# A change to a kernel

A Trainium2 kernel in Tile. Each change is traced through the code before it is run; then its result is given, and at the end why.

## The inputs

From the reference program:

~~~python
D_MODEL = 1024
BATCH = 1
SEQ = 1024
DEPTH = 1
ATT_HEADS = 8
ATT_KV_HEADS = 2
ATT_HEAD_DIM = 64
ATT_GROUP = ATT_HEADS // ATT_KV_HEADS
WINDOW = 128
ATT_BLOCK = 128
RET_HEADS = 4
RET_KEY_DIM = 128
RET_VAL_DIM = 256
RET_CHUNK = 128
D_FF = -(-8 * D_MODEL // (3 * 256)) * 256
EPS = 1e-6
ATT_Q_W = ATT_HEADS * ATT_HEAD_DIM
ATT_KV_W = ATT_KV_HEADS * ATT_HEAD_DIM
RET_QK_W = RET_HEADS * RET_KEY_DIM
RET_V_W = RET_HEADS * RET_VAL_DIM
IN_WIDTHS = (ATT_Q_W, ATT_KV_W, ATT_KV_W, RET_QK_W, RET_QK_W, RET_V_W, RET_V_W, D_MODEL, D_MODEL)
D_IN = sum(IN_WIDTHS)
kernel_name = "hybrid_swa_sink_alibi_retention_gated_swiglu"
_drawn_inputs = setup_inputs
def setup_inputs(seed: int = 0) -> dict:
    key = jax.random.key(seed)
    ks = jax.random.split(key, 16)
    f32 = jnp.float32
    def w(k, shape, fan_in):
        return jax.random.normal(k, shape, f32) * (fan_in ** -0.5)
    return {
        "x": jax.random.normal(ks[0], (BATCH, SEQ, D_MODEL), f32),
        "norm_mix": 1.0 + 0.02 * jax.random.normal(ks[1], (DEPTH, D_MODEL), f32),
        "w_in": w(ks[2], (DEPTH, D_MODEL, D_IN), D_MODEL),
        "att_sinks": 0.5 * jax.random.normal(ks[3], (DEPTH, ATT_HEADS), f32),
        "ret_gn_gain": 1.0 + 0.02 * jax.random.normal(ks[4], (DEPTH, RET_V_W), f32),
        "w_att_o": w(ks[5], (DEPTH, ATT_Q_W, D_MODEL), ATT_Q_W),
        "w_ret_o": w(ks[6], (DEPTH, RET_V_W, D_MODEL), RET_V_W),
        "w_out": w(ks[7], (DEPTH, D_MODEL, D_MODEL), D_MODEL),
        "norm_ffn": 1.0 + 0.02 * jax.random.normal(ks[8], (DEPTH, D_MODEL), f32),
        "w_gate": w(ks[9], (DEPTH, D_MODEL, D_FF), D_MODEL),
        "w_up": w(ks[10], (DEPTH, D_MODEL, D_FF), D_MODEL),
        "w_down": w(ks[11], (DEPTH, D_FF, D_MODEL), D_FF),
        "final_norm": 1.0 + 0.02 * jax.random.normal(ks[12], (D_MODEL,), f32),
    }
def setup_inputs(seed=0):
    import zlib
    import numpy as np
    out = dict(_drawn_inputs(seed))
    spreads = {}
    factors = {'norm_mix': 3.416,
     'att_sinks': 35.392,
     'ret_gn_gain': 8.0,
     'norm_ffn': 12.333,
     'final_norm': 8.352}
    for name, (base, spread) in spreads.items():
        noise = np.random.default_rng([zlib.crc32(name.encode()), seed]).standard_normal(out[name].shape)
        drawn = base * np.exp(spread * noise) if base else spread * noise
        out[name] = __import__('jax').numpy.asarray(drawn.astype(out[name].dtype))
    for name, factor in factors.items():
        out[name] = (out[name] * factor).astype(out[name].dtype)
    return out
~~~

## The kernel

This version passes the check below. Parts that the changes do not touch are left out, as marked.

~~~python
from contextlib import ExitStack
import numpy as np
import concourse.bass as bass
import concourse.tile as tile
from concourse import mybir
from concourse.masks import make_identity
from concourse._compat import with_exitstack
F32 = mybir.dt.float32
F32R = mybir.dt.float32r
AF = mybir.ActivationFunctionType
ALU = mybir.AluOpType
P = 128
S = 1024
D = 1024
FF = 2816
KD = D // P
NH = 2
HT = S // NH
NB = S // P
NF = FF // P
EPS = 1e-6
@with_exitstack
def trunk(ctx, tc, xT, gmix, gffn, ggn, gfin, sinks, w_in, w_rv, w_att_o, w_ret_o, w_out,
# ... lines 24 to 26 left out
    U_AK, U_AV, U_AQ, U_GR, U_GA, U_RQ, U_RK, U_RG = 0, 1, 2, 6, 14, 22, 26, 30
    const = ctx.enter_context(tc.tile_pool(name="const", bufs=1))
    sm = ctx.enter_context(tc.tile_pool(name="sm", bufs=3))
    up = ctx.enter_context(tc.tile_pool(name="up", bufs=NSLOT))
    wst = ExitStack()
    wp = wst.enter_context(tc.tile_pool(name="wp", bufs=4))
    dr = ctx.enter_context(tc.tile_pool(name="dr", bufs=1, space=bass.MemoryType.DRAM))
    pj = ctx.enter_context(tc.tile_pool(name="pj", bufs=4, space=bass.MemoryType.PSUM))
    pa = ctx.enter_context(tc.tile_pool(name="pa", bufs=4, space=bass.MemoryType.PSUM))
    def ut(name, dt=F32):
        return up.tile([P, HT], dt, tag="u", name=name)
    def bank(name):
        return pj.tile([P, 512], F32, tag="pj", name=name)
    def abank(name):
        return pa.tile([P, 512], F32, tag="pa", name=name)
    def cload(src, name, pool=None, dt=F32):
        t = (pool or const).tile(list(src.shape), dt, name=name)
        nc.gpsimd.dma_start(t, src)
        return t
    gmix_s = const.tile([P, KD], F32, name="gmix_s")
    nc.scalar.dma_start(gmix_s, gmix)
    ident = const.tile([P, P], F32, name="ident")
    make_identity(nc, ident)
    ones = const.tile([P, 1], F32, name="ones")
    nc.gpsimd.memset(ones, 1.0)
    mhalf = const.tile([P, 4], F32, name="mhalf")
    nc.gpsimd.memset(mhalf, -0.5)
    d_m1 = dr.tile([KD, NH, P, HT], F32, name="d_m1")
    d_gr = dr.tile([KD, NH, P, HT], F32, name="d_gr")
    d_on = dr.tile([KD, NH, P, HT], F32, name="d_on")
    d_x2 = dr.tile([KD, NH, P, HT], F32, name="d_x2")
    d_X = dr.tile([7, NF // 2, P, HT], F32, name="d_X")
    d_M = dr.tile([7, KD // 2, P, HT], F32, name="d_M")
    d_WS = dr.tile([KD // 2, 4, P, KD // 2 * P], F32, name="d_WS")
    d_S = dr.tile([2, KD // 2, P, NF // 2 * P], F32, name="d_S")
    def low(out, raw, hi, eng=None):
        (eng or nc.vector).tensor_tensor(out=out, in0=raw, in1=hi.bitcast(F32), op=ALU.subtract)
    def split(raw, hi, lo, eng=None):
        nc.scalar.copy(out=hi, in_=raw)
        low(lo, raw, hi, eng)
    def wpart(w, a, b=1024, eng=None):
        hi, lo, raw, src = w
        c = slice(a, min(b, src.shape[1]))
        nc.sync.dma_start(raw[:, c], src[:, c])
        split(raw[:, c], hi[:, c], lo[:, c], eng)
    def wload(src, name, defer=False):
        if len(src.shape) == 3:
            src = src.rearrange("p k c -> p (k c)")
        n = src.shape[1]
        raw = wp.tile([P, 1024], F32, tag="raw", name=name + "_r", bufs=2)
        hi = wp.tile([P, 1024], F32R, tag="whi", name=name + "_h")
        lo = wp.tile([P, 1024], F32R, tag="wlo", name=name + "_l")
        w = hi, lo, raw, src
        if not defer:
            wpart(w, 0)
        return w
    def mm3(ps, wh, wl, xh, xl, start, stop):
        nc.tensor.matmul(ps, lhsT=wh, rhs=xh, start=start, stop=False)
        nc.tensor.matmul(ps, lhsT=wh, rhs=xl, start=False, stop=False)
        nc.tensor.matmul(ps, lhsT=wl, rhs=xh, start=False, stop=stop)
    def proj_half(w, X, half, nk, name):
        wh, wl = w[:2]
        ps = bank(name)
        for k in range(nk):
            c = slice(k * P, (k + 1) * P)
            xh, xl = X[k][half]
            mm3(ps, wh[:, c], wl[:, c], xh, xl, k == 0, k == nk - 1)
        return ps
    def gained(src, g, name):
        hi = ut(name + "_h", F32R)
        lo = ut(name + "_l", F32R)
        nc.scalar.activation(hi, src, AF.Copy, scale=g)
        nc.vector.scalar_tensor_tensor(out=lo, in0=src, scalar=g, in1=hi.bitcast(F32), op0=ALU.mult, op1=ALU.subtract)
        return hi, lo
    def square_acc(acc, src, first, name):
        if first:
            nc.scalar.activation(acc, src, AF.Square)
        else:
            sq = ut(name)[:, :src.shape[1]]
            nc.scalar.activation(sq, src, AF.Square)
            nc.gpsimd.tensor_tensor(out=acc, in0=acc, in1=sq, op=ALU.add)
    between = []
    def tick():
        if between:
            between.pop(0)()
    def rstd_mms(accs, n, name, bank=bank):
        pss = bank(name + "_s")
        return pss, [lambda t=t, a=a, acc=acc: nc.tensor.matmul(
            pss[:, t:t + 1], lhsT=acc[:, t * P:(t + 1) * P], rhs=ones, start=a == 0, stop=a == len(accs) - 1,
            skip_group_check=True) for t in range(n // P) for a, acc in enumerate(accs)]
    def rstd_sum(accs, n, name, r=None, bank=bank):
        pss, mms = rstd_mms(accs, n, name, bank)
        for f in mms:
            f()
        return rstd_end(pss, n, name, r)
    def rstd_end(pss, n, name, r=None):
        nb = n // P
        if r is None:
            r = sm.tile([P, 4], F32, tag="rstd", name=name + "_r")[:, :nb]
        nc.vector.tensor_scalar(out=r, in0=pss[:, :nb], scalar1=1.0 / D, scalar2=EPS, op0=ALU.mult, op1=ALU.add)
        nc.gpsimd.tensor_tensor(out=r, in0=r, in1=mhalf[:, :nb], op=ALU.pow)
        return r
    def rstd_bcast(r, n, name, bank=bank):
        nb = n // P
        psb = bank(name + "_b")
        for t in range(nb):
            nc.tensor.matmul(psb[:, t * P:(t + 1) * P], lhsT=r[:, t:t + 1].broadcast_to([P, P]), rhs=ident,
                             start=True, stop=True)
        return psb[:, :n]
    xv = xT.rearrange("(k p) (h c) -> k h p c", p=P, h=NH)
    ov = outT.rearrange("(k p) c -> k p c", p=P)
    wz = const.tile([P, 256], mybir.dt.bfloat16, name="wz")
# ... lines 139 to 143 left out
    bc1 = [wp.tile([P, HT], F32, name=f"bc1{a}", bufs=1) for a in range(NH)]
    rn = const.tile([P, NB], F32, name="rn")
# ... lines 146 to 150 left out
    def xload(k, half):
        t = ut(f"x{k}{half}")
        lastx[0] = nc.sync.dma_start(t, xv[k, half])
        xs[k][half] = t
        hT[k][half] = gained(t, gmix_s[:, k:k + 1], f"z{k}{half}")
    def kv_step(ps, w, k, half):
        c = slice(k * P, (k + 1) * P)
        xh, xl = hT[k][half]
        mm3(ps, w[0][:, c], w[1][:, c], xh, xl, k == 0, k == KD - 1)
    W = {}
# ... lines 161 to 163 left out
    for half in range(NH):
# ... lines 165 to 185 left out
        if half == 1:
# ... lines 187 to 189 left out
            region.close()
        acc = ut(f"ssq{half}")
        for k in range(KD):
            square_acc(acc, xs[k][half], k == 0, f"sq{k}{half}")
        accs.append(acc)
    gffn_s = cload(gffn, "gffn_s")
    ggn_s = cload(ggn, "ggn_s")
# ... lines 197 to 199 left out
    def times_rstd(out, ps, half, scale=None):
        if scale is None:
            nc.vector.tensor_tensor(out=out, in0=ps, in1=bc1[half], op=ALU.mult)
        else:
            nc.vector.scalar_tensor_tensor(out=out, in0=ps, scalar=scale, in1=bc1[half], op0=ALU.mult, op1=ALU.mult)
    SG = {}
    def store(dst, t):
        nc.scalar.dma_start(dst, t)
    def ga_chunk(b, half):
        if half == 0:
            W["ga", b] = wload(w_in[U_GA + b], f"wga{b}")
        pg = proj_half(W["ga", b], hT, half, KD, f"ga_p{b}{half}")
        sg = ut(f"sga{b}{half}")
        times_rstd(sg, pg, half)
        nc.scalar.activation(sg, sg, AF.Sigmoid)
        SG[b, half] = sg
    with tc.tile_pool(name="kp", bufs=1) as kp:
        mask_s = cload(c_mask, "mask_s", kp, mybir.dt.int32)
        mT_s = cload(c_mT, "mT_s", kp)
        KH = [kp.tile([P, S], F32R, name=f"KH{g}") for g in range(2)]
        KL = [kp.tile([P, S], F32R, name=f"KL{g}") for g in range(2)]
        vT = []
        def kv_evac(half):
            hs = slice(half * HT, (half + 1) * HT)
            for g in range(2):
                r = slice(64 * g, 64 * g + 64)
                kd = ut(f"kd{g}{half}")
                ro = slice(64 * (1 - g), 64 * (1 - g) + 64)
                nc.vector.tensor_tensor(out=kd[r], in0=pk_[half][r], in1=bc1[half][r], op=ALU.mult)
                nc.scalar.copy(out=kd[ro], in_=kd[r])
                split(kd, KH[g][:, hs], KL[g][:, hs])
            t = ut(f"avT{half}")
            times_rstd(t, pv_[half], half)
            return t
        def v_prep(t, half):
            ps = abank(f"vn_p{half}")
            for b in range(4):
                nc.tensor.transpose(ps[:, b * P:(b + 1) * P], t[:, b * P:(b + 1) * P], ident)
            vh = ut(f"vh{half}", F32R)
            vl = ut(f"vl{half}", F32R)
            split(ps, vh, vl)
            vT.append((vh, vl))
        Q = {}
        B = {}
        att = [[None, None] for _ in range(4)]
        def q_mm(i, half):
            if half == 0:
                if i > 0:
                    W["q", i] = wload(w_in[U_AQ + i], f"waq{i}")
                B[i] = ut(f"bias{i}")
                nc.sync.dma_start(B[i][:, :256], c_bias[i])
                nc.sync.dma_start(B[i][:, 256:], c_bias0[i])
            return proj_half(W["q", i], hT, half, KD, f"aq_p{i}{half}")
        def q_evac(i, half, ps):
            t = ut(f"q{i}{half}")
            times_rstd(t, ps, half, 0.125)
            q = []
            for g in range(2):
                a = slice(64 * g, 64 * g + 64)
                o = slice(64 * (1 - g), 64 * (1 - g) + 64)
                qq = ut(f"Q{i}{half}{g}", F32R)
                nc.scalar.copy(out=qq[a], in_=t[a])
                low(qq[o], t[a], qq[a])
                q.append(qq)
            Q[i, half] = q
        def q_chunk(i, half):
            q_evac(i, half, q_mm(i, half))
        def spill_chunk(dst, unit, b, half, name):
            if half == 0:
                W[name, b] = wload(w_in[unit + b], f"w{name}{b}")
            ps = proj_half(W[name, b], hT, half, KD, f"{name}_p{b}{half}")
            t = ut(f"{name}{b}{half}")
            times_rstd(t, ps, half)
            store(dst[b, half], t)
        U = {}
        def s1(i, half, n2):
            if n2 == 0:
                U[i, half] = [sm.tile([P, 8], F32, tag=tg, name=f"{tg}{i}{half}") for tg in ("mx", "sums")] + [[]]
# ... lines 278 to 280 left out
            for m in range(2):
                nn = 2 * n2 + m
                n = 4 * half + nn
                ps = abank(f"sc{i}{n}")
                lo = P if n == 0 else 0
                for g in range(2):
                    ks = slice((n - 1) * P + lo, (n + 1) * P)
                    o = ps[:, g * 256 + lo:(g + 1) * 256]
                    lq = q[g][:, nn * P:(nn + 1) * P]
                    nc.tensor.matmul(o, lhsT=lq, rhs=KH[g][:, ks], start=True, stop=False)
# ... lines 291 to 293 left out
                s3 = sv.rearrange("p (g j) -> p g j", g=2)
                nc.scalar.copy(out=s3, in_=pv[:, :, 1, :])
                if n > 0:
                    nc.vector.copy_predicated(s3, mask_s.rearrange("p (g j) -> p g j", g=2), pv[:, :, 0, :])
                bt = B[i][:, 256:] if n == 0 else B[i][:, :256]
                for g in range(2):
                    c = slice(g * P, (g + 1) * P)
                    nc.vector.tensor_tensor_reduce(
                        out=sv[:, c], in0=sv[:, c], in1=bt[:, c], scale=1.0,
                        scalar=sink_s[:, 4 * g + i:4 * g + i + 1], op0=ALU.add, op1=ALU.max,
                        accum_out=mx[:, 2 * nn + g:2 * nn + g + 1])
            sts.append(st)
            js = slice(4 * n2, 4 * n2 + 4)
            nm = sm.tile([P, 4], F32, tag="nm", name=f"nm{i}{half}{n2}")
            es = sm.tile([P, 4], F32, tag="es", name=f"es{i}{half}{n2}")
# ... lines 309 to 324 left out
        PM = {}
        def s2(i, half, n2):
# ... lines 327 to 331 left out
            for d in range(2):
                t = ut(f"pm{i}{half}{n2}{d}")
                nc.vector.tensor_tensor(out=t.rearrange("p (c i) -> p c i", c=4),
                                        in0=pt.rearrange("p (c i) -> p c i", c=4),
                                        in1=mT_s[:, d:d + 1, :].broadcast_to([P, 4, P]), op=ALU.mult)
                hi = ut(f"pmh{i}{half}{n2}{d}", F32R)
                lo = ut(f"pml{i}{half}{n2}{d}", F32R)
                split(t, hi, lo)
                pair.append((hi, lo))
            PM[i, half, n2] = pair
        def s3(i, half, n2):
# ... lines 343 to 358 left out
            for g in range(2):
                r = slice(64 * g, 64 * g + 64)
                oh = ah[r, cs].rearrange("p (n i) -> p n i", n=2)
                ol = al[r, cs].rearrange("p (n i) -> p n i", n=2)
                split(pv[r, :, g, :], oh, ol)
        fills = []
        for i in range(4):
# ... lines 366 to 369 left out
        def fill(n=1):
            for _ in range(n):
                fills.pop(0)()
        def bc_store(half, r):
            nc.scalar.copy(out=bc1[half], in_=rstd_bcast(r, HT, f"rs1{half}", abank))
        bc_store(0, rr[0])
        pq = q_mm(0, 0)
# ... lines 377 to 385 left out
        units = [(i, h, n2) for i in range(4) for h in range(NH) for n2 in range(2)]
        for u in range(len(units) + 2):
            if u < len(units):
                s1(*units[u])
            if u == 0:
                fill()
                v_prep(vt0, 0)
            if u == 2:
                v_prep(vt1, 1)
            if 0 <= u - 1 < len(units):
                fill()
                s2(*units[u - 1])
            if u == 0 or (0 <= u - 2 < len(units)):
                if u % 2 == 0:
                    fill()
            if 0 <= u - 2 < len(units):
                s3(*units[u - 2])
        NGA = 8 - len(fills)
    rp = wst.enter_context(tc.tile_pool(name="rp", bufs=1))
    dt_s = cload(c_dt, "dt_s", rp)
    dq_s = cload(c_dq, "dq_s", rp)
    def weight_sums(m):
        a21, a22, a11, a12 = [ut(f"ws{m}{i}") for i in range(4)]
        for i, t in enumerate((a21, a22, a11, a12)):
            nc.sync.dma_start(t, w_out[m, :, i * 512:(i + 1) * 512])
        for i, (o, a, b) in enumerate(((a22, a21, a22), (a21, a21, a11), (a11, a22, a11), (a12, a11, a12))):
            nc.vector.tensor_tensor(out=o, in0=a, in1=b, op=ALU.add)
            store(d_WS[m, (0, 2, 1, 3)[i]], o)
    wo = None
    for b in range(KD):
        for half in range(NH):
# ... lines 417 to 426 left out
    RT = {}
    KSC = float(np.float32(128.0) ** np.float32(-0.5))
    def rqk_chunk(h, half, which):
        unit = {"q": U_RQ, "k": U_RK}[which] + h
        if half == 0:
            W["r" + which, h] = wload(w_in[unit], f"wr{which}{h}")
        ps = proj_half(W["r" + which, h], hT, half, KD, f"r{which}_p{h}{half}")
        t = ut(f"r{which}{h}{half}")
        times_rstd(t, ps, half, KSC if which == "k" else None)
        RT[which, h, half] = t
# ... lines 437 to 458 left out
    def r4(t):
        return t.rearrange("p (c i) -> p c i", c=4)
    def r1(h, half):
# ... lines 462 to 473 left out
        hl = ut(f"sTh{h}{half}", F32R), ut(f"sTl{h}{half}", F32R)
        split(sT, *hl)
        RT["s", h, half] = hl
        qd = ut(f"qd{h}{half}")
        nc.gpsimd.tensor_tensor(out=r4(qd), in0=r4(qT), in1=dq_s[:, h:h + 1, :].broadcast_to([P, 4, P]), op=ALU.mult)
        hl = ut(f"qdh{h}{half}", F32R), ut(f"qdl{h}{half}", F32R)
        split(qd, *hl)
        RT["qd", h, half] = hl
    def vch(h, c):
        vh, vl = RT["v", h, c // 2]
        cs = slice((c % 2) * 256, (c % 2 + 1) * 256)
        return vh[:, cs], vl[:, cs]
    def r2a(h, half):
        kh, kl = RT["kn", h, half]
        for c2 in range(2):
# ... lines 489 to 493 left out
            for c in cs_:
                dst = pst[:, (c % 2) * 256:(c % 2 + 1) * 256]
                new = rp.tile([P, 256], F32, tag="state", name=f"state{h}{c}", bufs=2)
# ... lines 497 to 502 left out
                shl = rp.tile([P, 512], F32R, tag="shl", name=f"shl{h}{c}", bufs=5)
                split(new, shl[:, :256], shl[:, 256:])
                RT["sh", h, c + 1] = shl
    def r2b(h, half):
# ... lines 507 to 509 left out
        for c2 in range(2):
            pso = abank(f"ro{h}{half}{c2}")
            y = ut(f"y{h}{half}{c2}")
            mv = sm.tile([P, 2, 2], F32, tag="mv", name=f"mv{h}{half}{c2}")
# ... lines 514 to 521 left out
            for cc in range(2):
                o = pso[:, cc * 256:(cc + 1) * 256]
                bst = sm.tile([P, 6], F32, tag="bst", name=f"bst{h}{half}{c2}{cc}")
                nc.vector.bn_stats(out=bst, in_=o)
                nc.vector.bn_aggr(out=mv[:, cc], in_=bst)
            rs = sm.tile([P, 2], F32, tag="rs2", name=f"rs2{h}{half}{c2}")
# ... lines 528 to 535 left out
    def r3(h, half):
        ys = RT["y", h, half]
        for f in range(2):
            pt = abank(f"yt{h}{half}{f}")
            for c in range(4):
                nc.tensor.transpose(pt[:, c * P:(c + 1) * P],
                                    ys[c // 2][:, (c % 2) * 256 + f * P:(c % 2) * 256 + (f + 1) * P], ident)
            t = ut(f"on{h}{f}{half}")
            nc.scalar.activation(t, pt, AF.Copy, scale=ggn_s[:, 2 * h + f:2 * h + f + 1])
            store(d_on[2 * h + f, half], t)
    ret = [[None, None] for _ in range(KD)]
    def rg_chunk(b, half):
# ... lines 548 to 550 left out
        on = ut(f"onr{b}{half}")
# ... lines 552 to 555 left out
        nc.vector.tensor_tensor(out=s, in0=s, in1=on, op=ALU.mult)
        hl = ut(f"reh{b}{half}", F32R), ut(f"rel{b}{half}", F32R)
        split(s, *hl)
        ret[b][half] = hl
    def proj_chunks(h):
        c = [lambda w=w, hf=hf: rqk_chunk(h, hf, w) for w in ("q", "k") for hf in range(NH)]
        return c + [lambda c2=c2: rv_chunk(h, c2) for c2 in range(4)]
    for f in proj_chunks(0):
        f()
    rest = [lambda b=b, hf=hf: rg_chunk(b, hf) for b in range(KD) for hf in range(NH)]
    for h in range(4):
        if h < 3:
            fl = proj_chunks(h + 1)
        else:
            fl = rest[:8]
        for half in range(NH):
            r1(h, half)
            fl.pop(0)()
            r2a(h, half)
            fl.pop(0)()
            r2b(h, half)
            fl.pop(0)()
            if h == 3:
                fl.pop(0)()
            r3(h, half)
            if h < 3:
                fl.pop(0)()
    for f in rest[8:]:
        f()
    gf_ = gffn_s
    hn = [[None, None] for _ in range(KD)]
    bc2 = [ut(f"bc2{half}") for half in range(NH)]
    accs2 = [[], []]
    x2t = [[None, None] for _ in range(KD)]
    QN = ["b11", "b21", "t2", "t3", "t4", "t1", "b22"]
    STAGES = list(zip((1, 2, 6, 7, 4, 5, 3), QN))
    held, now = [], [0]
    MG, MW, MT = {}, {}, {}
    def m_load(b, half):
        sg = ut(f"sgr{b}{half}")
        m1 = ut(f"m1r{b}{half}")
        nc.sync.dma_start(sg, d_gr[b, half])
        nc.sync.dma_start(m1, d_m1[b, half])
        MG[b, half] = sg, m1
    def m_gate(b, half):
        nc.scalar.activation(MG[b, half][0], MG[b, half][0], AF.Sigmoid)
    def m_raw(b):
        MW[b] = fraw(w_ret_o[b].rearrange("p k c -> p (k c)"), f"wro{b}_r")
    def m_cut(b):
        MW[b] = [fsplit(MW[b][:, c:c + 512], f"wro{b}{c}") for c in (0, 512)]
    def m_mm(b, half):
        ps = bank(f"ro_p{b}{half}")
        for k in range(KD):
            wh, wl = MW[b][k // 4]
            c = slice(k % 4 * P, (k % 4 + 1) * P)
            xh, xl = ret[k][half]
            mm3(ps, wh[:, c], wl[:, c], xh, xl, k == 0, k == KD - 1)
        MT[b, half] = ps
    def four_sums(get, put, names):
        def one():
            t1, t3 = names(1), get(0, 1)
            nc.vector.tensor_tensor(out=t1, in0=get(0, 0), in1=t3, op=ALU.subtract)
            nc.vector.tensor_tensor(out=t3, in0=t3, in1=get(1, 1), op=ALU.subtract)
            put("t1", t1, 2)
            put("t3", t3, 2)
            return t1
        def two(t1):
            t2, t4 = names(2), get(1, 0)
            nc.vector.tensor_tensor(out=t2, in0=get(1, 1), in1=t1, op=ALU.add)
            nc.vector.tensor_tensor(out=t4, in0=t4, in1=t2, op=ALU.subtract)
            put("t2", t2, 2)
            put("t4", t4, 2)
        return one, two
    def m_keep(j):
        return lambda q, t, d: held.append((now[0] + d - 1, lambda: store(d_M[QN.index(q), j], t)))
    def m_evac(b, half):
        sg, m1 = MG.pop((b, half))
        nc.vector.tensor_tensor(out=sg, in0=MT[b, half], in1=sg, op=ALU.mult)
        nc.vector.tensor_tensor(out=m1, in0=m1, in1=sg, op=ALU.add)
        MT[b, half] = m1
        j = b // 2
        if (b % 2, half) != (0, 1):
            m_keep(j)({(0, 0): "b11", (1, 0): "b21", (1, 1): "b22"}[b % 2, half], m1, 1)
        if b % 2 and half:
            one, two = four_sums(lambda r, c: MT[2 * j + r, c], m_keep(j), lambda i: ut(f"m{i}s{j}"))
            two(one())
    MX = {q: [None] * (KD // 2) for q in QN}
    MR, OW, OB, N2 = {}, {}, {}, {}
    def ox_load(q, j):
        if (q, j) == ("b11", KD // 2 - 1):
            MR[q, j] = MT[KD - 2, 0]
            return
        t = ut(f"mr{q}{j}")
        nc.sync.dma_start(t, d_M[QN.index(q), j])
        MR[q, j] = t
    def ox_hi(q, j):
        hl = ut(f"M{q}{j}h", F32R), ut(f"M{q}{j}l", F32R)
        nc.scalar.copy(out=hl[0], in_=MR[q, j])
        MX[q][j] = hl
    def ox_lo(q, j):
        low(MX[q][j][1], MR.pop((q, j)), MX[q][j][0])
    def ow_raw(k, m):
        c = lambda i: w_out[m, :, i * 512:(i + 1) * 512]
        src = {1: lambda: c(2), 2: lambda: c(3), 4: lambda: c(1), 5: lambda: d_WS[m, 0], 6: lambda: d_WS[m, 1],
               7: lambda: d_WS[m, 2], 3: lambda: d_WS[m, 3]}[k]()
        t = fr.tile([P, 1024], F32, tag="fraw", name=f"or{k}{m}", bufs=4)[:, :512]
        nc.sync.dma_start(t, src)
        OW[k, m] = t
    def ow_cut(k, m):
        OW[k, m] = fsplit(OW[k, m], f"ow{k}{m}")
    def o_mm(k, q, m):
        b = {2: 1, 3: 5}.get(k, k)
        if k not in (2, 3):
            OB[b, m] = (bank if b in (1, 5) else abank)(f"o{b}_{m}")
        product(OB[b, m], OW[k, m], MX[q], k not in (2, 3), True)
    def o_x(b, half):
        t = ut(f"x2{b}{half}")
        nc.sync.dma_start(t, xv[b, half])
        x2t[b][half] = t
    def o_done(b, half, last):
        t = x2t[b][half]
        held.append((now[0] + 1, lambda: store(d_x2[b, half], t)))
        acc = accs2[half]
        if last or not acc:
            acc.append(ut(f"ssq2{b}{half}"))
            nc.scalar.activation(acc[-1], t, AF.Square)
        else:
            square_acc(acc[0], t, False, f"sq2{b}{half}")
    def o_evac(k, m):
        tt = nc.vector.tensor_tensor
        ps = OB[{2: 1, 3: 5}.get(k, k), m]
        x11, x12, x21, x22 = [x2t[2 * m + r][c] for r in range(2) for c in range(NH)]
        if k == 1:
            N2[m] = ut(f"on{m}")
            nc.scalar.copy(out=N2[m], in_=ps)
        elif k == 2:
            tt(out=x11, in0=ps, in1=x11, op=ALU.add)
            o_done(2 * m, 0, False)
        elif k == 6:
            tt(out=N2[m], in0=ps, in1=N2[m], op=ALU.subtract)
            tt(out=x12, in0=x12, in1=N2[m], op=ALU.subtract)
        elif k == 7:
            tt(out=N2[m], in0=ps, in1=N2[m], op=ALU.add)
            tt(out=x21, in0=x21, in1=N2[m], op=ALU.add)
            tt(out=x22, in0=x22, in1=N2[m], op=ALU.add)
        elif k == 4:
            tt(out=x21, in0=ps, in1=x21, op=ALU.add)
            o_done(2 * m + 1, 0, m > 1)
        elif k == 5:
            tt(out=x22, in0=x22, in1=ps, op=ALU.subtract)
            o_done(2 * m + 1, 1, False)
        else:
            tt(out=x12, in0=ps, in1=x12, op=ALU.add)
            o_done(2 * m, 1, m > 1)
    def normed(b, half):
        t = x2t[b][half]
        nc.vector.scalar_tensor_tensor(out=t, in0=t, scalar=gf_[:, b:b + 1], in1=bc2[half],
                                       op0=ALU.mult, op1=ALU.mult)
        hn[b][half] = t
    def bc2_store(half, r):
        nc.scalar.copy(out=bc2[half], in_=rstd_bcast(r, HT, f"rs2{half}"))
    NJ = KD // 2
    X7 = {q: [None] * NJ for q in ("b11", "b21", "b22", "t1", "t2", "t3", "t4")}
    def xhi(q, j, t):
        hl = ut(f"X{q}{j}h", F32R), ut(f"X{q}{j}l", F32R)
        nc.scalar.copy(out=hl[0], in_=t)
        X7[q][j] = hl
    def xlo(q, j, t):
        low(X7[q][j][1], t, X7[q][j][0])
    fst = ExitStack()
    fr = fw = fx = None
    NFILL, LEAD = 8, 6
    def wt(name):
        return fx.tile([P, HT], F32, tag="wt", name=name, bufs=NWT)
    def fraw(src, name):
        t = fr.tile([P, 1024], F32, tag="fraw", name=name, bufs=4)
        nc.sync.dma_start(t, src)
        return t
    def fsplit(src, name):
        hi = fw.tile([P, 512], F32R, tag="fwh", name=name + "_h", bufs=8)
        lo = fw.tile([P, 512], F32R, tag="fwl", name=name + "_l", bufs=8)
        split(src, hi, lo)
        return hi, lo
    def fsum(a, b, name):
        t = fr.tile([P, 512], F32, tag="fsum", name=name, bufs=4)
        nc.vector.tensor_tensor(out=t, in0=a, in1=b, op=ALU.add)
        return t
    E = mybir.EngineType
    manual = ExitStack()
    manual.enter_context(tc.manual_schedule(engines={E.DVE, E.Activation, E.Pool, E.SP}))
    steps, at = [], {}
    def ahead(k, f):
        at.setdefault(max(k, 0), []).append(f)
    def open_pools():
        nonlocal fr, fw, fx
        wst.close()
        fx = fst.enter_context(tc.tile_pool(name="fx", bufs=1, reuse_waits="tile"))
        fr = fst.enter_context(tc.tile_pool(name="fr", bufs=1, reuse_waits="tile"))
        fw = fst.enter_context(tc.tile_pool(name="fw", bufs=1, reuse_waits="tile"))
    NOEVAC = lambda: None
    MW[0] = wload(w_ret_o[0], "wro0")
    MW[0] = [[x[:, c:c + 512] for x in MW[0][:2]] for c in (0, 512)]
    for b in range(KD):
        for half in range(NH):
            k = len(steps)
            ahead(k - 3, lambda b=b, half=half: m_load(b, half))
            ahead(k - 1, lambda b=b, half=half: m_gate(b, half))
            if half == 0 and b > 2:
                ahead(k - 4, lambda b=b: m_raw(b))
                ahead(k - 3, lambda b=b: m_cut(b))
            steps.append([lambda b=b, half=half: m_mm(b, half), lambda b=b, half=half: m_evac(b, half)])
    def first():
        open_pools()
        for b in (1, 2):
            m_raw(b)
        for b in (1, 2):
            m_cut(b)
        m_evac(0, 0)
        m_evac(0, 1)
    steps[0][1], steps[1][1] = NOEVAC, first
    NM0 = len(steps)
    for si, (k, q) in enumerate(STAGES):
        for m in range(4):
            t = len(steps)
            ahead(max(t - LEAD - 2, NM0 - 3), lambda a=(k, m): ow_raw(*a))
            ahead(max(t - LEAD, NM0 - 2), lambda a=(k, m): ow_cut(*a))
            if si == 0:
                ahead(NM0 - 3 + m // 3, lambda a=(q, m): ox_load(*a))
                ahead(NM0 - 2 + m // 3, lambda a=(q, m): ox_hi(*a))
                ahead(NM0 - 2 + m // 3, lambda a=(q, m): ox_lo(*a))
            if si + 1 < len(STAGES):
                nq = STAGES[si + 1][1]
                ahead(t - 3, lambda a=(nq, m): ox_load(*a))
                ahead(t - 1, lambda a=(nq, m): ox_hi(*a))
                ahead(t, lambda a=(nq, m): ox_lo(*a))
            for b, half in {2: [(0, 0)], 6: [(0, 1)], 7: [(1, 0), (1, 1)]}.get(k, []):
                ahead(t - 2, lambda b=2 * m + b, half=half: o_x(b, half))
            steps.append((lambda a=(k, q, m): o_mm(*a), lambda a=(k, m): o_evac(*a)))
    NWO = len(steps)
    def product(ps, w, xs, start, stop):
        for j, (xh, xl) in enumerate(xs):
            c = slice(j * P, (j + 1) * P)
            for i, (a, x) in enumerate(((0, xh), (0, xl), (1, xh))):
                nc.tensor.matmul(ps, lhsT=w[a][:, c], rhs=x, start=start and j == 0 and i == 0,
                                 stop=stop and j == len(xs) - 1 and i == 2, skip_group_check=True)
                tick()
    A21, A22 = slice(0, 512), slice(512, 1024)
    A11, A12 = A21, A22
    SIL, AT = {}, {}
    def keep(q, p, t, d):
        held.append((now[0] + d, lambda: store(d_X[QN.index(q), p], t)))
    def again(p):
        t = ut(f"a0{p}")
        nc.sync.dma_start(t, d_X[0, p])
        AT[p, 0, 0] = t
    def token_sums(p, i):
        if i == 0:
            AT[p] = four_sums(lambda r, c: AT[p, r, c], lambda q, t, d: keep(q, p, t, d), lambda i: wt(f"a{i}{p}"))
            AT[p, "t1"] = AT[p][0]()
        else:
            AT[p][1](AT[p, "t1"])
    class Unit:
        def __init__(self, src, name, p, gate):
            self.src, self.name, self.p, self.gate, self.s = src, name, p, gate, {}
        def raw(self, key):
            c = slice(0, 1024) if key[:2] == "ra" else slice(1024, 2048)
            self.s[key] = fraw(self.src[:, c], f"{self.name}_{key}")
        def cut(self, key, src):
            self.s[key] = fsplit(src, f"{self.name}_{key}")
        def add(self, key, a, b):
            self.s[key] = fsum(a, b, f"{self.name}_{key}")
        def done(self, r, c, t):
# ... lines 828 to 831 left out
            else:
# ... lines 833 to 835 left out
                if (r, c) == (1, 1) and 2 * self.p < NFILL:
                    held.append((now[0], lambda: again(self.p)))
                if (r, c) != (0, 1):
                    keep({(0, 0): "b11", (1, 1): "b22", (1, 0): "b21"}[r, c], self.p, s, 3)
                else:
                    for i in range(2):
                        held.append((now[0] + 1 + i, lambda i=i: token_sums(self.p, i)))
        def mm(self, k):
            s, n = self.s, self.name
            get = {1: bank, 6: abank, 7: abank, 5: bank, 4: abank}.get(k)
            b = {2: 1, 3: 5}.get(k, k)
            if get:
                s["b", k] = get(f"{n}_{k}")
            w, q = {1: ("a11", "b11"), 2: ("a12", "b21"), 3: ("w4", "b22"), 4: ("a22", "t4"), 5: ("w1", "t1"),
                    6: ("w2", "t2"), 7: ("w3", "t3")}[k]
            product(s["b", b], s[w], X7[q], k not in (2, 3), True)
        def evac(self, k):
            s, n = self.s, self.name
            tt = nc.vector.tensor_tensor
            if k == 1:
                s["p1"] = ut(n + "_p1")
                nc.scalar.copy(out=s["p1"], in_=s["b", 1])
            elif k == 2:
                self.done(0, 0, s["b", 1])
# ... lines 860 to 891 left out
        def sums(self, k, rb):
            s = self.s
            if k == 1:
                self.add("s1", s["ra"][:, A21], s["ra"][:, A22])
            elif k == 2:
                self.add("s2", s["s1"], s[rb][:, A11])
            elif k == 3:
                self.add("s3", s["ra"][:, A21], s[rb][:, A11])
            else:
                self.add("s4", s["s2"], s[rb][:, A12])
# ... lines 902 to 910 left out
    for k, (u, q) in enumerate(fsteps, NWO):
        steps.append((lambda u=u, q=q: u.mm(q), lambda u=u, q=q: u.evac(q)))
        full = u not in units[:NFILL]
        rb = "rb" if full else "rc"
        if q == 1:
            ahead(k - LEAD - 3, lambda u=u: u.raw("rb"))
            if full:
                ahead(k - LEAD - 2, lambda u=u: u.raw("ra"))
                for d, i in ((1, 1), (0, 2), (-1, 3), (-3, 4)):
                    ahead(k - LEAD - d, lambda u=u, i=i: u.sums(i, "rb"))
        if q == 6 and not full:
            ahead(k - LEAD - 4, lambda u=u: u.raw("ra"))
            ahead(k - LEAD - 3, lambda u=u: u.raw("rc"))
            for d, i in ((2, 1), (1, 2), (0, 3), (-2, 4)):
                ahead(k - LEAD - d, lambda u=u, i=i: u.sums(i, "rc"))
        ahead(k - LEAD, lambda u=u, q=q, rb=rb: u.prep(q, "rb" if q in (1, 2) else rb))
    class Items:
        def __init__(self):
            self.l, self.due, self.i = [], [], 0
        def add(self, f):
            self.l.append(f)
        def split(self, q, j, t, d=2):
            n = len(self.l)
            self.due += [(n + d - 1, lambda: xhi(q, j, t())), (n + d + 1, lambda: xlo(q, j, t()))]
        def take(self, n):
            for _ in range(n):
                for f in [f for i, f in self.due if i <= self.i]:
                    f()
                self.due = [(i, f) for i, f in self.due if i > self.i]
                if self.l:
                    self.l.pop(0)()
                self.i += 1
    def tt2(out, name, a, b, op):
        out[0] = ut(name) if name else a()
        nc.vector.tensor_tensor(out=out[0], in0=a(), in1=b(), op=op)
    late0, late1 = Items(), Items()
    for b in range(KD):
        late0.add(lambda b=b: normed(b, 0))
        late0.split("b21" if b % 2 else "b11", b // 2, lambda b=b: hn[b][0])
    T = [[[None] for _ in range(5)] for _ in range(NJ)]
    for j in range(NJ):
# ... lines 952 to 956 left out
        late1.add(lambda j=j, a=o1, b=t1: tt2(T[j][2], f"t2_{j}", a, b, ALU.add))
        late1.split("t2", j, t2)
    for j in range(NJ):
        e0, o0, e1, o1 = [lambda j=j, d=d, h=h: hn[2 * j + d][h] for h in range(NH) for d in range(2)]
        t1, t2, t3, t4 = [lambda j=j, i=i: T[j][i][0] for i in range(1, 5)]
        late1.add(lambda j=j, a=e1, b=o1: tt2(T[j][3], None, a, b, ALU.subtract))
        late1.split("t3", j, t3)
        late1.split("t1", j, t1, 3)
    for j in range(NJ):
        e0, o0, e1, o1 = [lambda j=j, d=d, h=h: hn[2 * j + d][h] for h in range(NH) for d in range(2)]
        t1, t2, t3, t4 = [lambda j=j, i=i: T[j][i][0] for i in range(1, 5)]
        late1.add(lambda j=j, a=o0, b=t2: tt2(T[j][4], None, a, b, ALU.subtract))
        late1.split("t4", j, t4)
        late1.split("b22", j, o1, 3)
    NG, NM = NF // 2, KD // 2
    PIECES = [range(0, 4), range(4, 8), range(8, 11)]
    ND = len(steps)
    XD = {q: [None] * NG for q in QN}
    XR, DW, DB, SB = {}, {}, {}, {}
# ... lines 976 to 978 left out
    def x_load(q, j):
        if (q, j) == ("b11", NG - 1):
            XR[q, j] = AT[j, 0, 0]
            return
        t = ut(f"r{q}{j}")
        nc.sync.dma_start(t, d_X[QN.index(q), j])
        XR[q, j] = t
    def x_hi(q, j):
        hl = ut(f"D{q}{j}h", F32R), ut(f"D{q}{j}l", F32R)
        nc.scalar.copy(out=hl[0], in_=XR[q, j])
        XD[q][j] = hl
    def x_lo(q, j):
        low(XD[q][j][1], XR.pop((q, j)), XD[q][j][0])
    def dw_raw(k, m, pc):
        js = PIECES[pc]
        n = len(js) * P
        c = slice(js[0] * P, js[0] * P + n)
        a = fr.tile([P, 1024], F32, tag="fraw", name=f"dr{k}{m}{pc}", bufs=4)
        src = {1: [W11], 2: [W12], 6: [d_S[0], W11], 7: [W21, W11], 4: [W22], 5: [d_S[0]], 3: [d_S[1], W12]}[k]
        for i, w in enumerate(src):
            nc.sync.dma_start(a[:, i * 512:i * 512 + n], w[m, :, c])
        r = [a[:, i * 512:i * 512 + n] for i in range(len(src))]
        DW[k, m, pc] = r
    def dw_sum(k, m, pc):
        r = DW[k, m, pc]
        c = slice(PIECES[pc][0] * P, (PIECES[pc][-1] + 1) * P)
        for i in range(1, len(r)):
            t = fr.tile([P, 512], F32, tag="fsum", name=f"dt{k}{m}{pc}{i}", bufs=4)[:, :len(PIECES[pc]) * P]
            nc.vector.tensor_tensor(out=t, in0=r[0], in1=r[i], op=ALU.add)
            r[0] = t
            if k == 6:
                held.append((now[0] + 1, lambda t=t: store(d_S[1, m, :, c], t)))
    def s1_raw(m, pc):
        js = PIECES[pc]
        n = len(js) * P
        c = slice(js[0] * P, js[0] * P + n)
        a = fr.tile([P, 1024], F32, tag="fraw", name=f"ds{m}{pc}", bufs=4)
        for i, w in enumerate((W21, W22)):
            nc.sync.dma_start(a[:, i * 512:i * 512 + n], w[m, :, c])
        DW["s1", m, pc] = a, n, c
    def s1_sum(m, pc):
        a, n, c = DW.pop(("s1", m, pc))
        t = a[:, :n]
        nc.vector.tensor_tensor(out=t, in0=a[:, :n], in1=a[:, 512:512 + n], op=ALU.add)
        held.append((now[0] + 1, lambda: store(d_S[0, m, :, c], t)))
    def dw_cut(k, m, pc):
        r = DW.pop((k, m, pc))[0]
        n = len(PIECES[pc]) * P
        hi = fw.tile([P, 512], F32R, tag="fwh", name=f"dwh{k}{m}{pc}", bufs=8)[:, :n]
        lo = fw.tile([P, 512], F32R, tag="fwl", name=f"dwl{k}{m}{pc}", bufs=8)[:, :n]
        split(r, hi, lo)
        SB[k, m, pc] = hi, lo
    def d_mm(k, q, m, pc, cs):
        b = {2: 1, 3: 5}.get(k, k)
        if pc == 0 and k not in (2, 3):
            DB[b, m] = (bank if b in (1, 5) else abank)(f"d{b}_{m}")
        xs_ = [(h[:, cs], l[:, cs]) for h, l in (XD[q][j] for j in PIECES[pc])]
        product(DB[b, m][:, cs], SB[k, m, pc], xs_, pc == 0 and k not in (2, 3), pc == 2)
    def x2load(b, half):
        t = ut(f"y{b}{half}")
        nc.sync.dma_start(t, d_x2[b, half])
        x2[b][half] = t
    N_, acc3 = {}, [None, None]
    def d_square(t, half):
        if acc3[half] is None:
            acc3[half] = ut(f"ssq3{half}")
            square_acc(acc3[half], t, True, "")
        else:
            square_acc(acc3[half], t, False, f"sq3{half}")
    def d_evac(k, m, cs):
        tt = nc.vector.tensor_tensor
        ps = DB[{2: 1, 3: 5}.get(k, k), m]
        x11, x12, x21, x22 = x2[2 * m][0], x2[2 * m][1], x2[2 * m + 1][0], x2[2 * m + 1][1]
        if k == 1:
            N_[m] = ut(f"dn{m}")
            nc.scalar.copy(out=N_[m], in_=ps)
        elif k == 2:
            tt(out=x11, in0=ps, in1=x11, op=ALU.add)
            d_square(x11, 0)
        elif k == 6:
            tt(out=N_[m], in0=ps, in1=N_[m], op=ALU.subtract)
            tt(out=x12, in0=x12, in1=N_[m], op=ALU.subtract)
        elif k == 7:
            tt(out=N_[m], in0=ps, in1=N_[m], op=ALU.add)
            tt(out=x21, in0=x21, in1=N_[m], op=ALU.add)
            tt(out=x22, in0=x22, in1=N_[m], op=ALU.add)
        elif k == 4:
            tt(out=x21, in0=ps, in1=x21, op=ALU.add)
            d_square(x21, 0)
        elif k == 5:
            tt(out=x22, in0=x22, in1=ps, op=ALU.subtract)
            d_square(x22, 1)
        else:
            tt(out=x12[:, cs], in0=ps[:, cs], in1=x12[:, cs], op=ALU.add)
            if cs == FULL:
                d_square(x12, 1)
            else:
                sq = ut(f"sq3l{m}{cs.start}")[:, :256]
                nc.scalar.activation(sq, x12[:, cs], AF.Square)
                sq3.setdefault(cs.start, []).append(sq)
    FULL, LOW, HIGH = slice(0, HT), slice(0, 256), slice(256, HT)
    sq3 = {}
    for si, (k, q) in enumerate(STAGES):
        runs = [(m, FULL) for m in range(NM)]
        if k == 3:
            runs = [(0, FULL), (1, FULL), (2, LOW), (3, LOW), (2, HIGH), (3, HIGH)]
        for ri, (m, cs) in enumerate(runs):
            for pc in range(3):
                t = len(steps)
                i = 3 * ri + pc
                if cs != HIGH:
                    ahead(t - LEAD - 2, lambda a=(k, m, pc): dw_raw(*a))
                    ahead(t - LEAD - 1, lambda a=(k, m, pc): dw_sum(*a))
                    ahead(t - LEAD, lambda a=(k, m, pc): dw_cut(*a))
                if si + 1 < len(STAGES) and i < NG:
                    nq = STAGES[si + 1][1]
                    ahead(t - 2, lambda a=(nq, i): x_load(*a))
                    ahead(t + 0, lambda a=(nq, i): x_hi(*a))
                    ahead(t + 1, lambda a=(nq, i): x_lo(*a))
                if pc == 0:
                    for b, half in {2: [(0, 0)], 6: [(0, 1)], 7: [(1, 0), (1, 1)]}.get(k, []):
                        ahead(t - 1, lambda b=2 * m + b, half=half: x2load(b, half))
                steps.append((lambda a=(k, q, m, pc, cs): d_mm(*a),
                              (lambda a=(k, m, cs): d_evac(*a)) if pc == 2 else lambda: None))
    for i in range(3 * NM):
        ahead(ND - 60 + 4 * i, lambda a=(i // 3, i % 3): s1_raw(*a))
        ahead(ND - 58 + 4 * i, lambda a=(i // 3, i % 3): s1_sum(*a))
    for j in range(NG):
        ahead(ND - 6 + j // 3, lambda j=j: x_load("b11", j))
        ahead(ND - 5 + j // 3, lambda j=j: x_hi("b11", j))
        ahead(ND - 4 + j // 3, lambda j=j: x_lo("b11", j))
    def finish(psb, half, cs, bs, post=held):
        n = cs.stop - cs.start
        o = ut(f"o{bs[0]}{half}{cs.start}").rearrange("p (b c) -> p b c", c=n)
        for d, b in enumerate(bs):
            nc.vector.scalar_tensor_tensor(out=o[:, d], in0=x2[b][half][:, cs], scalar=gfin_s[:, b:b + 1],
                                           in1=psb, op0=ALU.mult, op1=ALU.mult)
        f = lambda: out_dma(nc.sync, o, half, cs, bs)
        if post is None:
            f()
        else:
            post.append((now[0] + 1, f))
    def out_dma(eng, o, half, cs, bs):
        step = bs[1] - bs[0] if len(bs) > 1 else 1
        c0 = half * HT + cs.start
        eng.dma_start(ov[bs[0]:bs[-1] + 1:step, :, c0:c0 + cs.stop - cs.start].rearrange("b p c -> p b c"), o[:, :len(bs)])
    pre, post = {}, {}
    def stats(k, accs, n, name, use, bank=bank, gap=1):
        box = []
        def q():
            box.append(rstd_mms(accs(), n, name, bank))
            between.extend(box[0][1])
        def e():
            while between:
                tick()
            box.append(rstd_end(box[0][0], n, name))
        pre.setdefault(k, []).append(q)
        post.setdefault(k, []).append(e)
        post.setdefault(k + gap, []).append(lambda: use(box[1]))
    stats(NM0 + 21, lambda: accs2[0], HT, "rs20", lambda r: bc2_store(0, r))
    stats(NWO + 1, lambda: accs2[1], HT, "rs21", lambda r: bc2_store(1, r))
    fin = []
    def fin_half0(r):
        psb = rstd_bcast(r, HT, "rs30", abank)
        fin.extend([lambda b=b: finish(psb, 0, FULL, [b]) for b in range(KD)])
    def fin_low(r):
        psb = rstd_bcast(r, 256, "rs31", abank)
        fin.extend([lambda b=b: finish(psb, 1, LOW, [b, b + 2]) for b in (0, 1, 4, 5)])
    NL = len(steps)
    K4 = ND + 5 * 12
    stats(K4 + 3, lambda: [acc3[0]], HT, "rs30", fin_half0, abank)
    stats(NL - 5, lambda: [acc3[1][:, LOW]] + sq3[0], 256, "rs31", fin_low, abank)
    for k, (mm, evac) in enumerate(steps):
        now[0] = k
        for f in at.get(k, []):
            f()
        for f in pre.get(k, []):
            f()
        mm()
        evac()
        for f in post.get(k, []):
            f()
        if k >= NM0 + 22:
            late0.take(3)
        if k >= NWO + 2:
            late1.take(3)
        if fin and (k >= NL - 4 or k % 2):
            fin.pop(0)()
        due = [f for d, f in held if d <= k]
        held[:] = [(d, f) for d, f in held if d > k]
        for f in due:
            f()
    n = 256
    ys = {}
    for b in (3, 5, 7):
        y = ut(f"fy{b}")[:, :n]
        nc.scalar.activation(y, x2[b][1][:, HIGH], AF.Copy, scale=gfin_s[:, b:b + 1])
        ys[b] = y
    nb = n // P
    sqs = [acc3[1][:, HIGH]] + sq3[256]
    pss = [abank(f"rs3l{t}") for t in range(nb)]
    r = sm.tile([P, 4], F32, tag="rstd", name="rs3l_r")[:, :nb]
    for a, acc in enumerate(sqs):
        for t in range(nb):
            nc.tensor.matmul(pss[t][:, :1], lhsT=acc[:, t * P:(t + 1) * P], rhs=ones,
                             start=a == 0, stop=a == len(sqs) - 1)
    for t in range(nb):
        nc.vector.tensor_scalar(out=r[:, t:t + 1], in0=pss[t][:, :1], scalar1=1.0 / D, scalar2=EPS,
                                op0=ALU.mult, op1=ALU.add)
    nc.gpsimd.tensor_tensor(out=r, in0=r, in1=mhalf[:, :nb], op=ALU.pow)
    for f in fin:
        f()
    for _, f in held:
        f()
    psb = rstd_bcast(r, n, "rs3l", abank)
    rb = ut("rb3")[:, :n]
    nc.scalar.copy(out=rb, in_=psb)
    finish(psb, 1, HIGH, [0, 2], None)
    finish(psb, 1, HIGH, [4, 6], None)
# ... lines 1198 to 1205 left out
NSLOT = 70
NWT = 4
# ... lines 1208 to 1231 left out
def _units(w, cols):
    k = w.shape[0] // P
    n = w.shape[1] // cols
    return w.reshape(k, P, n, cols).transpose(2, 1, 0, 3)
def _quads(w):
    k, n = w.shape[0] // (2 * P), w.shape[1] // (2 * P)
    q = w.reshape(k, 2, P, n, 2, P).transpose(3, 2, 4, 1, 0, 5)[:, :, ::-1]
    return q.reshape(n, P, 4 * k * P)
def _half_units(w, cols):
    u = _units(w, cols)
    n, _, k, _ = u.shape
    return u.reshape(n, P, 2, k // 2, cols).transpose(0, 2, 1, 3, 4)
def _layout(i):
    f = {k: np.asarray(v) for k, v in i.items()}
    W = f["w_in"][0]
# ... lines 1247 to 1269 left out
def kernel(**inputs):
# ... lines 1271 to 1274 left out
    for name, a in _layout(inputs).items():
        a = np.ascontiguousarray(a)
        arrays[f"in_{name}_dram"] = a
        args.append(nc.dram_tensor(f"in_{name}_dram", a.shape, mybir.dt.from_np(a.dtype), kind="ExternalInput").ap())
    out = nc.dram_tensor("out_0_dram", (D, S), F32, kind="ExternalOutput").ap()
# ... lines 1280 to 1285 left out
~~~

## The check

Each version is built for the chip and then run in the instruction-level simulator with its race detector on. The run must end, and the outputs must be finite and agree with the reference within bounds. A version can fail by a data race, a semaphore race, a deadlock, NaN or inf, wrong values, a read of memory that it has not written, or a refusal by the build. The simulator fills memory that was never written with NaN and refuses most reads of bytes that still belong to an earlier tile. Tile gives a tile its slot at its first write; tiles of one tag take their slots in the order in which the code first writes them, while other ready work may be reordered; a deadlock over slots is found when the kernel is built.

## Change 1, to the kernel above

~~~diff
--- before.py
+++ after.py
@@ -589,7 +589,7 @@
     x2t = [[None, None] for _ in range(KD)]
     QN = ["b11", "b21", "t2", "t3", "t4", "t1", "b22"]
     STAGES = list(zip((1, 2, 6, 7, 4, 5, 3), QN))
-    held, now = [], [0]
+    held, now, lowq = [], [0], []
     MG, MW, MT = {}, {}, {}
     def m_load(b, half):
         sg = ut(f"sgr{b}{half}")
@@ -675,7 +675,9 @@
     def o_done(b, half, last):
         t = x2t[b][half]
         held.append((now[0] + 1, lambda: store(d_x2[b, half], t)))
-        acc = accs2[half]
+        held.append((now[0] + 1, lambda: o_square(b, half, last)))
+    def o_square(b, half, last):
+        t, acc = x2t[b][half], accs2[half]
         if last or not acc:
             acc.append(ut(f"ssq2{b}{half}"))
             nc.scalar.activation(acc[-1], t, AF.Square)
@@ -732,10 +734,16 @@
         nc.sync.dma_start(t, src)
         return t
     def fsplit(src, name):
-        hi = fw.tile([P, 512], F32R, tag="fwh", name=name + "_h", bufs=8)
-        lo = fw.tile([P, 512], F32R, tag="fwl", name=name + "_l", bufs=8)
-        split(src, hi, lo)
+        n = src.shape[1]
+        hi = fw.tile([P, 512], F32R, tag="fwh", name=name + "_h", bufs=8)[:, :n]
+        lo = fw.tile([P, 512], F32R, tag="fwl", name=name + "_l", bufs=8)[:, :n]
+        nc.scalar.copy(out=hi, in_=src)
+        lowq.append(lambda: low(lo, src, hi))
         return hi, lo
+    def lows():
+        for f in lowq:
+            f()
+        lowq.clear()
     def fsum(a, b, name):
         t = fr.tile([P, 512], F32, tag="fsum", name=name, bufs=4)
         nc.vector.tensor_tensor(out=t, in0=a, in1=b, op=ALU.add)
@@ -777,8 +785,9 @@
     for si, (k, q) in enumerate(STAGES):
         for m in range(4):
             t = len(steps)
-            ahead(max(t - LEAD - 2, NM0 - 3), lambda a=(k, m): ow_raw(*a))
-            ahead(max(t - LEAD, NM0 - 2), lambda a=(k, m): ow_cut(*a))
+            r = max(t - LEAD - 2, NM0 - 3 + (t - NM0) // 2)
+            ahead(r, lambda a=(k, m): ow_raw(*a))
+            ahead(max(t - LEAD, r + 1), lambda a=(k, m): ow_cut(*a))
             if si == 0:
                 ahead(NM0 - 3 + m // 3, lambda a=(q, m): ox_load(*a))
                 ahead(NM0 - 2 + m // 3, lambda a=(q, m): ox_hi(*a))
@@ -1023,11 +1032,7 @@
         held.append((now[0] + 1, lambda: store(d_S[0, m, :, c], t)))
     def dw_cut(k, m, pc):
         r = DW.pop((k, m, pc))[0]
-        n = len(PIECES[pc]) * P
-        hi = fw.tile([P, 512], F32R, tag="fwh", name=f"dwh{k}{m}{pc}", bufs=8)[:, :n]
-        lo = fw.tile([P, 512], F32R, tag="fwl", name=f"dwl{k}{m}{pc}", bufs=8)[:, :n]
-        split(r, hi, lo)
-        SB[k, m, pc] = hi, lo
+        SB[k, m, pc] = fsplit(r, f"dw{k}{m}{pc}")
     def d_mm(k, q, m, pc, cs):
         b = {2: 1, 3: 5}.get(k, k)
         if pc == 0 and k not in (2, 3):
@@ -1045,6 +1050,8 @@
             square_acc(acc3[half], t, True, "")
         else:
             square_acc(acc3[half], t, False, f"sq3{half}")
+    def later_square(t, half):
+        held.append((now[0] + 1, lambda: d_square(t, half)))
     def d_evac(k, m, cs):
         tt = nc.vector.tensor_tensor
         ps = DB[{2: 1, 3: 5}.get(k, k), m]
@@ -1054,7 +1061,7 @@
             nc.scalar.copy(out=N_[m], in_=ps)
         elif k == 2:
             tt(out=x11, in0=ps, in1=x11, op=ALU.add)
-            d_square(x11, 0)
+            later_square(x11, 0)
         elif k == 6:
             tt(out=N_[m], in0=ps, in1=N_[m], op=ALU.subtract)
             tt(out=x12, in0=x12, in1=N_[m], op=ALU.subtract)
@@ -1064,14 +1071,14 @@
             tt(out=x22, in0=x22, in1=N_[m], op=ALU.add)
         elif k == 4:
             tt(out=x21, in0=ps, in1=x21, op=ALU.add)
-            d_square(x21, 0)
+            later_square(x21, 0)
         elif k == 5:
             tt(out=x22, in0=x22, in1=ps, op=ALU.subtract)
-            d_square(x22, 1)
+            later_square(x22, 1)
         else:
             tt(out=x12[:, cs], in0=ps[:, cs], in1=x12[:, cs], op=ALU.add)
             if cs == FULL:
-                d_square(x12, 1)
+                later_square(x12, 1)
             else:
                 sq = ut(f"sq3l{m}{cs.start}")[:, :256]
                 nc.scalar.activation(sq, x12[:, cs], AF.Square)
@@ -1150,6 +1157,7 @@
     stats(NL - 5, lambda: [acc3[1][:, LOW]] + sq3[0], 256, "rs31", fin_low, abank)
     for k, (mm, evac) in enumerate(steps):
         now[0] = k
+        lows()
         for f in at.get(k, []):
             f()
         for f in pre.get(k, []):
~~~

### Trace

1. Hunks in order.
 - `held, now, lowq`: a new Python list.
 - `o_done`: the Square moves to a `held` entry through `o_square`; touches tag "u" (sq2, ssq2) and `accs2`.
 - `fsplit`: slices to `n`, emits the scalar copy at once and queues the subtraction that writes `lo`; `lows()` drains the queue. Tags fwh, fwl, plus the lifetimes of fraw and fsum.
 - `ow_raw`/`ow_cut`: new step numbers.
 - `dw_cut`: calls `fsplit`.
 - `later_square`: `d_square` moves to `held` for k = 2, 4, 5 and the FULL case of 3; touches `acc3`.
 - Main loop: `lows()` right after `now[0] = k`.

2. Can a product read `lo` before it is written? For an ordinary stage the cut is at t-LEAD = t-6, `lows()` at the head of step t-5 and the product at t. Tightest case: `first` is the evac of step 1 and calls `m_cut(1)` and `m_cut(2)`; step 2 starts with `lows()`, then `m_mm(1, 0)` reads MW[1]. The four halves are written first. For b = 3 the cut is at step 3, the low at 4, the product at 6. `MW[0]` comes from `wload`, whose `split` remains immediate. No product precedes its low word.

3. The new o-stage numbers, with u = t - NM0 and steps relative to NM0: r = max(u-8, -3 + u//2), cut = max(u-6, r+1).
 - u=0,1: raw -3, cut -2, low -1, products 0 and 1.
 - u=2,3: raw -2, cut -1, low 0.
 - u=6,7: raw 0, cut 1, low 2.
 - u=9: raw 1, cut 3, low 4. u=11: raw 3, cut 5. u=27: raw 19, cut 21, product 27.
 Every low precedes its product by at least one step (u=1: low -1; u=2: low 0). At equal steps raw and cut cannot swap, since cut ≥ r+1. The d_WS sources start at u=8, and their stores are traced in `weight_sums`, well earlier.

4. Does the deferred read keep fraw too long (4 slots)? At step -2 raws u=2,3 join u=0,1: four. At step -1 `lows()` reads u=0,1 for the last time before raws u=4,5 are issued: four. At step 1: u=6..9, four. At step 2 lows of 6,7 come first, leaving 8, 9, 10: three. From u=11 to u=27 the w_out raws alone are three. The earlier m raws end with b=7: raw 10, low 12, while u=0 starts at 13. In the down stage raw t-8, cut t-6, low t-5 gives three. The count holds there.

5. Units: `prep` and `evac` are partly left out, as is the build of `fsteps`. A full unit starting at k loads rb at k-9 and ra at k-8; when a22 is cut, with its low at the head of the step after, depends on the left-out order of the steps. The next rb at k-2 meets old ra and perhaps one or two s1 tiles: at most four. For the short units ra, rc and the next ra, rc give four at their step k-4. A wait beyond four would stall SP, and the stalled load would wait for an ACT copy and a DVE low whose own inputs were loaded earlier, so a stall alone makes no cycle. The fsum tiles (s4 low at k+1; next s1 at k, s2 at k+1) also stay within four.

6. fwh and fwl, 8 each. One cut per step and a product six steps later: hi is live for t..t+6, seven. At relative steps 0 and 1: u=0..5 is six, u=1..7 is seven; at step -1, b=7 (2) plus u=0..3 is six. lo starts a step later, so fewer. HIGH runs reuse the LOW tiles of m=2,3: the products of indices 5..11 at the last cut make seven. First writes of lo follow list order, the same as the calls. No slot shortage appears.

7. Is the raw or hi altered between cut and low? OW and MW raws are only read. `dw_sum` finishes at t-7, before the cut, and makes a fresh fsum tile; `s1_sum` writes in place but its tile is stored, never cut. `lambda: low(lo, src, hi)` closes over the locals of one call, so each entry keeps its own tiles. The visible code has no overwriter. Even a slot reuse would be ordered by Tile, since it tracks the deferred read as an access.

8. Do the squares come after `normed` overwrites x2t in place? Half 0: the last is k=4, m=3 at NM0+19; `held` date 20, run at the end of step 20. `stats(NM0 + 21, ...)` calls `accs()` at step 21, so the list has its three entries (ssq200, then m=2 and 3). `late0` starts at NM0+22. Half 1: k=3, m=3 at NM0+27, run at the end of NM0+28 = NWO; stats at NWO+1 and `late1` at NWO+2. All squares read the unscaled value, and `o_square` takes `b, half, last` as arguments, so nothing binds late.

9. Down stage: k=4 fills ND+48..59; its last square runs at the end of ND+60, stats at K4+3 = ND+63. k=5 ends at ND+71, square at 72. k=3 FULL: m=0 at 74, m=1 at 77, squares at 75 and 78. NL = ND+90 and the LOW stats are at ND+85, after `sq3[0]` at 80 and 83. x11, x21, x22, x12 are final when queued; `finish` only reads them. `acc3[1]` is complete for the tail too.

10. Operand legality and names. hi is written by ScalarE as F32R over `[:, :n]` with n = 512 or 384, the same view form the removed dw lines used; low is a VectorE subtract over SBUF with all operands starting at partition 0, so the Trainium skill's two-quadrant hang condition is not met. `src.shape[1]` is already taken on tiles in `square_acc`. The new outer `r` in the stage loop is not captured: printed lambdas take r as a parameter. `lowq` exists before the first `fsplit`.

11. Could the extra distance on ACT and DVE close a cycle through "u" (70 slots)? A sq tile is now first written one step later, after the next step's loads, and dies at once on GpSimd. The x tiles it reads live on to `normed` or `finish` anyway. The total of "u" cannot be formed from the printed lines; the growth is a shift of one transient tile. PSUM tiles are freed no later than before: the o and d evacuations still read the bank in the same step, and the squares read SBUF only.

12. Weighing: the riskiest new access is the product in step 2 reading the low halves that `first` queued in step 1; `lows()` directly after `now[0] = k` closes it. The remaining doubt is slot pressure in the left-out unit steps and "u". The forecast is that the version builds and agrees.

Verdict before the run: it passes the check (chance of passing: 86 in 100).

### Result

The version passed the check.

## Why change 1 passed

A near version deadlocked:

~~~text
DeadlockException: Deadlock detected!
Tile or20_6817 (needed by I-6818, InstDMACopy from kernel.py::662) is waiting for a slot of tag 'fraw' of pool 'fr' (bufs=4); all of that tag's slots are held by or10_6801, or11_6807, or12_6811, or13_6815.
If the tiles on a line above must be live at the same time, raise bufs= for their tag or give some of them another tag.
  line 1287, in kernel: with tile.TileContext(nc) as tc:
~~~

From that version to this one:

~~~diff
--- before.py
+++ after.py
@@ -786,6 +786,7 @@
         for m in range(4):
             t = len(steps)
-            ahead(max(t - LEAD - 2, NM0 - 3), lambda a=(k, m): ow_raw(*a))
-            ahead(max(t - LEAD, NM0 - 2), lambda a=(k, m): ow_cut(*a))
+            r = max(t - LEAD - 2, NM0 - 3 + (t - NM0) // 2)
+            ahead(r, lambda a=(k, m): ow_raw(*a))
+            ahead(max(t - LEAD, r + 1), lambda a=(k, m): ow_cut(*a))
             if si == 0:
                 ahead(NM0 - 3 + m // 3, lambda a=(q, m): ox_load(*a))
~~~

The tightest place is the four-slot tag "fraw" where the w_out stages begin. `fsplit` now copies hi at once and queues `low(lo, src, hi)`, so a raw tile is read for the last time by `lows()` at the head of the step after its cut. With u = t - NM0, `r = max(t - LEAD - 2, NM0 - 3 + (t - NM0) // 2)` loads two tiles at NM0-3 and two at NM0-2. It issues u=4 and 5 at NM0-1, after `lows()` there has emitted the last reads of u=0 and 1.

The near version used `max(t - LEAD - 2, NM0 - 3)`: u=0 to 5 were all requested at NM0-3. Its message shows the fifth, or20, waiting while or10 to or13 hold the four slots.

Code order suggests how the wait closes (likely; the message names only the slots). SP stalls at or20. Behind it, at NM0-2, stands `ox_load` of b21 tile 1, which first writes a "u" tile before `ox_hi` of b11 tile 2 does. That `ox_hi` then waits for its turn in tag "u", its `ox_lo` blocks DVE, and the queued lows that would free or10 stand behind it. With an immediate `split`, or10's low precedes all this, which protected the original kernel.

On a chip. No chip run of this version is shown, and a pass in the simulator leaves that open.

The trace in hindsight. The forecast was right. Step 4 decided it: recounted after `lows()`, the raws held are u=0..3 at NM0-2, four at NM0-1, u=6..9 at NM0+1, and 8, 9, 10 at NM0+2.

Step 5 is false where it concludes that "a stall alone makes no cycle". The near version stalled on a fifth fraw tile, or20, and deadlocked. Step 12 left its doubt over slots in the wrong place, the left-out unit steps and "u"; the tight place was fraw around NM0-3 to NM0-1.

Step 5 also rested on the left-out `fsteps` and `prep`, and step 11 could not total "u". The pass settles both for this build.

To carry over. When a tile's last read is deferred to a later step under a manual schedule, recount its slots at each phase start where loads bunch up. If a load exceeds them, follow what stands behind it on its queue and in shared tags to the deferred read.
